# A change to a kernel

A Trainium2 kernel in Tile. Each change is traced through the code before it is run; then its result is given, and at the end why.

## The inputs

From the reference program:

~~~python
D_MODEL = 1024
BATCH = 1
SEQ = 2048
DEPTH = 1
W_RWKV = D_MODEL // 2
HD_RWKV = 64
H_RWKV = W_RWKV // HD_RWKV
LORA_DECAY = 32
LORA_ICLR = 32
LORA_GATE = 96
GN_EPS = 64e-5
W_GLA = D_MODEL - W_RWKV
DV_GLA = 128
H_GLA = W_GLA // DV_GLA
DK_GLA = DV_GLA // 2
LORA_GK = 16
GK_NORMALIZER = 16.0
GLA_CHUNK = 64
GLA_EPS = 1e-5
D_FF = ((8 * D_MODEL // 3 + 255) // 256) * 256
RMS_EPS = 1e-6
RWKV_SPLITS = (W_RWKV, W_RWKV, W_RWKV, LORA_DECAY, LORA_ICLR, LORA_GATE)
GLA_SPLITS = (H_GLA * DK_GLA, H_GLA * DK_GLA, W_GLA, W_GLA, LORA_GK)
D_RWKV_IN = sum(RWKV_SPLITS)
D_GLA_IN = sum(GLA_SPLITS)
D_IN = D_RWKV_IN + D_GLA_IN
kernel_name = "hymba_rwkv7_gla_swiglu"
_first_inputs = setup_inputs
_narrow_inputs = setup_inputs
~~~

The reference program's inputs, by name, type and shape:

~~~text
x: float32 [1, 2048, 1024]
rms1_g: float32 [1, 1024]
w_in: float32 [1, 1024, 3248]
mu_shift: float32 [1, 1696]
decay_base: float32 [1, 512]
decay_up: float32 [1, 32, 512]
iclr_base: float32 [1, 512]
iclr_up: float32 [1, 32, 512]
gate_up: float32 [1, 96, 512]
k_k: float32 [1, 512]
k_a: float32 [1, 512]
r_k: float32 [1, 8, 64]
lnx_w: float32 [1, 512]
lnx_b: float32 [1, 512]
gk_up: float32 [1, 16, 256]
gk_bias: float32 [1, 256]
gla_norm_g: float32 [1, 128]
w_out: float32 [1, 1024, 1024]
rms2_g: float32 [1, 1024]
ffn_gate: float32 [1, 1024, 2816]
ffn_up: float32 [1, 1024, 2816]
ffn_down: float32 [1, 2816, 1024]
final_g: float32 [1024]
~~~

## The kernel

This version passes the check below. Parts that the changes do not touch are left out, as marked.

~~~python
from contextlib import ExitStack
import heapq
import itertools
import math
import numpy as np
import concourse.bass as bass
import concourse.tile as tile
from concourse import mybir
F32 = mybir.dt.float32
F32R = mybir.dt.float32r
BF16 = mybir.dt.bfloat16
I32 = mybir.dt.int32
AF = mybir.ActivationFunctionType
ALU = mybir.AluOpType
PSUM = bass.MemoryType.PSUM
DRAM = bass.MemoryType.DRAM
D = 1024
KT = D // 128
D_FF = 2816
NF = D_FF // 128
BLK = 512
NCH = BLK // 64
NPR = BLK // 128
HP = 4
NZ = 26
CDEC = math.exp(-0.5)
RMS_EPS = 1e-6
GN_EPS = 64e-5
GLA_EPS = 1e-5
ZR, ZK, ZV, ZL, ZG, ZQ, ZKG, ZVG, ZOG = 0, 4, 8, 12, 13, 14, 16, 18, 22
V_MU, V_DB, V_IB, V_KK, V_KA, V_RK, V_LW, V_LB, V_GB, V_NG, V_G1 = 0, 14, 18, 22, 26, 30, 34, 38, 42, 44, 45
NV = 53
C_ID, C_MS, C_MI, C_CA, C_SEL, C_ONE, C_CEN, C_DEL = 0, 128, 192, 256, 384, 386, 514, 642
NC_ = 642 + 256
def const_block():
# ... lines 36 to 39 left out
    c[:, C_MS:C_MS + 64] = (p % 64)[:, None] < t[None, :]
    c[:, C_MI:C_MI + 64] = (p % 64)[:, None] <= t[None, :]
    same = (p // 64)[:, None] == (p // 64)[None, :]
    c[:, C_CA:C_CA + 128] = same & (p[:, None] <= p[None, :])
    c[:, C_SEL:C_SEL + 2] = (p // 64)[:, None] == np.arange(2)[None, :]
    c[:, C_ONE:C_ONE + 128] = same
    c[:, C_CEN:C_CEN + 128] = np.eye(128) - same / 64.0
# ... lines 47 to 49 left out
    c[:, C_DEL:C_DEL + 256] = d.reshape(128, 256)
    return c
class K:
    def __init__(self, tc, T, ins, out, mix_out=None):
        self.tc, self.nc, self.T, self.I, self.out = tc, tc.nc, T, ins, out
        self.mix_out = mix_out
    def build(self):
        tc, nc = self.tc, self.nc
        with ExitStack() as ctx:
            self.dram = ctx.enter_context(tc.tile_pool(name="dram", bufs=1, space=DRAM))
            self.mix = self.mix_out if self.mix_out is not None else \
                self.dram.tile([self.T // 128, 128, KT, 128], F32, name="mix")
            self.small = ctx.enter_context(tc.tile_pool(name="small", bufs=2))
            self.base = ctx.enter_context(tc.tile_pool(name="base", bufs=1))
            self.ident = self.base.tile([128, 128], F32, name="ident")
            nc.sync.dma_start(out=self.ident, in_=self.I["cst"][:, C_ID:C_ID + 128])
            with ExitStack() as a:
                self.phase_a(a)
            with ExitStack() as b:
                self.phase_b(b)
    def rsqrt(self, x, n, name, keep=None):
        nc = self.nc
        y = (keep or self.small).tile([128, n], F32, name=name + "_y", bufs=8 if keep else 2)
        t = self.small.tile([128, n], F32, name=name + "_t")
        nc.vector.tensor_scalar(out=y.bitcast(I32), in0=x.bitcast(I32), scalar1=1, scalar2=None,
                                op0=ALU.arith_shift_right)
        nc.vector.tensor_scalar(out=y.bitcast(I32), in0=y.bitcast(I32), scalar1=-1.0,
                                scalar2=float(0x5F3759DF), op0=ALU.mult, op1=ALU.add)
        for _ in range(3):
            nc.vector.tensor_tensor(out=t, in0=y, in1=y, op=ALU.mult)
            nc.vector.scalar_tensor_tensor(out=t, in0=t, scalar=-0.5, in1=x, op0=ALU.mult, op1=ALU.mult)
            nc.vector.scalar_tensor_tensor(out=y, in0=t, scalar=1.5, in1=y, op0=ALU.add, op1=ALU.mult)
        return y
    def row_scale(self, x, pool, tag, bufs, keep=None):
        nc = self.nc
        ss = self.small.tile([128, 2], F32, name="rn_ss")
        junk = pool.tile([128, 512], F32, name="rn_sq", tag=tag, bufs=bufs)
        for i in range(2):
            nc.scalar.activation(out=junk, in_=x[:, i * 512:i * 512 + 512], func=AF.Square, accum_out=ss[:, i:i + 1])
        s1 = self.small.tile([128, 1], F32, name="rn_s1")
        nc.vector.tensor_tensor(out=s1, in0=ss[:, 0:1], in1=ss[:, 1:2], op=ALU.add)
        nc.vector.tensor_scalar(out=s1, in0=s1, scalar1=1.0 / D, scalar2=RMS_EPS, op0=ALU.mult, op1=ALU.add)
        return self.rsqrt(s1, 1, "rn", keep)
    def to_channels(self, xs, g, nhi, nlo, j, pool, tag, bufs):
        nc = self.nc
        for half in range(KT // 4):
            ps = pool.tile([128, 4, 128], F32, name="tch", tag=tag, bufs=bufs)
            for k in range(4):
                kk = half * 4 + k
                nc.tensor.transpose(out=ps[:, k, :], in_=xs[:, kk * 128:(kk + 1) * 128], identity=self.ident)
            for k in range(4):
                kk = half * 4 + k
                h = nhi[:, kk, j * 128:(j + 1) * 128]
                l = nlo[:, kk, j * 128:(j + 1) * 128]
                nc.scalar.activation(out=h, in_=ps[:, k, :], func=AF.Copy, scale=g[:, kk:kk + 1])
                nc.vector.scalar_tensor_tensor(out=l, in0=ps[:, k, :], scalar=g[:, kk:kk + 1], in1=h.bitcast(F32),
                                               op0=ALU.mult, op1=ALU.subtract)
    def phase_a(self, ctx):
        tc, nc, I = self.tc, self.nc, self.I
        self.ca = ca = ctx.enter_context(tc.tile_pool(name="ca", bufs=1))
        self.s = ctx.enter_context(tc.tile_pool(name="s", bufs=2))
        self.pp = ctx.enter_context(tc.tile_pool(name="pp", bufs=1, space=PSUM))
        cst = ca.tile([128, NC_ - 128], F32, name="cst")
        nc.sync.dma_start(out=cst, in_=I["cst"][:, 128:])
        cv = lambda a, n: cst[:, a - 128:a - 128 + n]
        self.ms, self.mi, self.cau = cv(C_MS, 64), cv(C_MI, 64), cv(C_CA, 128)
        self.sel, self.one, self.cen = cv(C_SEL, 2), cv(C_ONE, 128), cv(C_CEN, 128)
        self.dlt = cv(C_DEL, 256)
        self.scn = ca.tile([128, NCH, 64], BF16, name="scn")
        nc.gpsimd.memset(self.scn, 1.0)
        nc.gpsimd.memset(self.scn[:, :, 0:1], 0.0)
        self.scn = self.scn.rearrange("p c t -> p (c t)")
        self.vec = vec = ca.tile([128, NV], F32, name="vec")
        nc.sync.dma_start(out=vec, in_=I["vec"])
        self.om = ca.tile([128, 14], F32, name="om")
        nc.vector.tensor_scalar(out=self.om, in0=vec[:, V_MU:V_MU + 14], scalar1=-1.0, scalar2=1.0,
                                op0=ALU.mult, op1=ALU.add)
        self.hv = ca.tile([128, NV], F32, name="hv")
        nc.vector.tensor_scalar(out=self.hv, in0=vec, scalar1=0.5, scalar2=None, op0=ALU.mult)
        self.oka = ca.tile([128, 4], F32, name="oka")
        nc.vector.tensor_scalar(out=self.oka, in0=self.hv[:, V_KA:V_KA + 4], scalar1=-1.0, scalar2=1.0,
                                op0=ALU.mult, op1=ALU.add)
        def stack(name, n, order):
            raw = self.s.tile([96, n], F32, name="wst_raw", tag="ta", bufs=5)
            for i in range(3):
                nc.sync.dma_start(out=raw[32 * i:32 * i + 32, :], in_=I[name])
            w = ca.tile([96, n], F32R, name="w_" + name)
            nc.scalar.copy(out=w, in_=raw)
            lo = slice(32 * order, 32 * order + 32)
            nc.vector.tensor_tensor(out=w[lo, :], in0=raw[lo, :], in1=w[lo, :].bitcast(F32), op=ALU.subtract)
            return w
        self.wd_s = stack("dup", 512, 1)
        self.wa_s = stack("iup", 512, 1)
        self.wgk_s = stack("gkup", 256, 2)
        self.wg = ca.tile([96, 512], F32, name="wg")
        nc.sync.dma_start(out=self.wg, in_=I["gup"])
        self.cr = ca.tile([128, 14], F32, name="cr")
        nc.gpsimd.memset(self.cr, 0.0)
        self.S = []
        for hp in range(HP):
            pair = [ca.tile([128, 128], F32, name=f"S{hp}_{i}") for i in range(2)]
            for t in pair:
                nc.gpsimd.memset(t, 0.0)
            self.S.append(pair)
        self.SG = []
        for j in range(2):
            t = ca.tile([128, 128], F32, name=f"SG{j}")
            nc.gpsimd.memset(t, 0.0)
            self.SG.append(t)
        self.Pm = []
        for i in range(2):
            t = ca.tile([128, NCH, 65], F32, name=f"Pm{i}")
            nc.gpsimd.memset(t[:, :, 0:1], 1.0)
            self.Pm.append(t)
        self.rkv, self.ab, self.gla, self.lo = {}, {}, {}, {}
        self.run()
    def run(self):
# ... lines 167 to 172 left out
        waiting = {}
        while q:
# ... lines 175 to 179 left out
            if isinstance(r, str):
                if r in self.done:
                    heapq.heappush(q, (max(t, self.done[r]), i, name, gen))
                else:
                    waiting.setdefault(r, []).append((t, i, name, gen))
            elif isinstance(r, tuple):
                self.done[r[0]] = t
# ... lines 187 to 193 left out
    def some(gen, n):
        while n:
            r = next(gen)
            if isinstance(r, float):
                n -= 1
            yield r
    def streams(self):
        nb = self.T // BLK
# ... lines 202 to 217 left out
        def sa():
            for b in range(nb):
                for hp in range(HP):
                    yield from self.stage_a(b, hp)
        def sa2():
            for b in range(nb):
                for hp in range(HP):
                    yield from self.stage_a2(b, hp)
        def sb():
            for b in range(nb):
                for hp in range(HP):
                    yield from self.stage_b(b, hp)
        def sg():
            for b in range(nb):
                for j in range(2):
                    yield from self.gmix(b, j)
        return [("b", sb()), ("a2", sa2()), ("a", sa()), ("g", sg()), ("z", zs())]
    def nstat(self, b):
        nc = self.nc
        rs = []
        for j in range(NPR):
            x = self.s.tile([128, D], F32, name="x", tag="b4", bufs=3)
            r0 = b * BLK + j * 128
            nc.sync.dma_start(out=x, in_=self.I["x"][r0:r0 + 128, :])
            rs.append(self.row_scale(x, self.pp, "ma", 2, self.s))
            yield 0.0
        self.lo["rs", b] = rs
    def nprep(self, b):
        nc = self.nc
        nh, nl = [], []
        rs = self.lo["rs", b]
        xb = self.I["x"][b * BLK:(b + 1) * BLK, :].rearrange("(j p) d -> p j d", p=128)
        for kp in range(KT // 2):
            x = self.s.tile([128, NPR, 256], F32, name="xk", tag="b4", bufs=3)
            nc.sync.dma_start(out=x, in_=xb[:, :, kp * 256:(kp + 1) * 256])
            for j in range(NPR):
                nc.vector.tensor_scalar(out=x[:, j, :], in0=x[:, j, :], scalar1=rs[j], scalar2=None, op0=ALU.mult)
            for i in range(2):
                k = kp * 2 + i
                ps = self.ma("tch", [128, BLK])
                for j in range(NPR):
                    nc.tensor.transpose(out=ps[:, j * 128:(j + 1) * 128], in_=x[:, j, i * 128:(i + 1) * 128],
                                        identity=self.ident)
                h = self.s.tile([128, BLK], F32R, name="nh", bufs=8)
                l = self.s.tile([128, BLK], F32R, name="nl", bufs=8)
                g = self.vec[:, V_G1 + k:V_G1 + k + 1]
                nc.scalar.activation(out=h, in_=ps, func=AF.Copy, scale=g)
                nc.vector.scalar_tensor_tensor(out=l, in0=ps, scalar=g, in1=h.bitcast(F32),
                                               op0=ALU.mult, op1=ALU.subtract)
                nh.append(h)
                nl.append(l)
            yield 0.5
        self.nh, self.nl = nh, nl
    def ma(self, name, shape):
        return self.pp.tile(shape, F32, name=name, tag="ma", bufs=2)
    def mb(self, name, shape):
        return self.pp.tile(shape, F32, name=name, tag="mb", bufs=2)
    def tz(self, name):
        return self.s.tile([128, BLK], F32, name=name, tag="tz", bufs=3)
    def ta(self, name):
        return self.s.tile([128, BLK], F32, name=name, tag="ta", bufs=5)
    def tb(self, name):
        return self.s.tile([128, BLK], F32, name=name, tag="tb", bufs=2)
    def tg(self, name):
        return self.s.tile([128, BLK], F32, name=name, tag="tg", bufs=2)
    def zmm(self, ct):
        nc = self.nc
        raw = self.s.tile([128, KT, 128], F32, name="w_raw", bufs=1)
        nc.sync.dma_start(out=raw, in_=self.I["win"][ct].rearrange("p (k c) -> p k c", k=KT))
        whi = self.s.tile([128, KT, 128], F32R, name="w_hi", bufs=2)
        wlo = self.s.tile([128, KT, 128], F32R, name="w_lo", bufs=2)
        nc.scalar.copy(out=whi, in_=raw)
        nc.gpsimd.tensor_tensor(out=wlo, in0=raw, in1=whi.bitcast(F32), op=ALU.subtract)
        ps = self.pp.tile([128, BLK], F32, name="zd", bufs=2)
# ... lines 292 to 296 left out
    def shift(self, ps, i, rows=128):
        nc = self.nc
        sh = self.s.tile([128, BLK + 1], F32, name="sh", bufs=1)
        nc.gpsimd.tensor_copy(out=sh[0:rows, 0:1], in_=self.cr[0:rows, i:i + 1])
        nc.scalar.activation(out=sh[0:rows, 1:], in_=ps[0:rows], func=AF.Copy,
                             scale=self.vec[0:rows, V_MU + i:V_MU + i + 1])
        nc.gpsimd.tensor_copy(out=self.cr[0:rows, i:i + 1], in_=sh[0:rows, BLK:BLK + 1])
        return sh
    def shifted(self, ps, i, o, rows=128):
        sh = self.shift(ps, i, rows)
        self.nc.vector.scalar_tensor_tensor(out=o[0:rows], in0=ps[0:rows], scalar=self.om[0:rows, i:i + 1],
                                            in1=sh[0:rows, 0:BLK], op0=ALU.mult, op1=ALU.add)
        return o
    ZT = 9.0
    def lora_l(self, b):
        nc = self.nc
        ps = self.zmm(ZL)
# ... lines 314 to 316 left out
        self.lo["dw", b] = self.s.tile([96, BLK], F32R, name="dw", bufs=1)
        self.lo["da", b] = self.s.tile([96, BLK], F32R, name="da", bufs=1)
        self.lo["dg", b] = self.s.tile([96, BLK], F32R, name="dg", bufs=1)
        for src, dst, same, lo in ((th[0:32], self.lo["dw", b], 0, 2), (t1[32:64], self.lo["da", b], 1, 2), (t1[64:96], self.lo["dg", b], 2, 1)):
# ... lines 321 to 326 left out
    def lora_g(self, b):
        nc = self.nc
        ps = self.zmm(ZG)
        t2 = self.shifted(ps, 13, self.tz("lor"), rows=96)
        self.lo["sg", b] = self.s.tile([96, BLK], F32, name="sg", bufs=1)
        nc.scalar.activation(out=self.lo["sg", b], in_=t2[0:96], func=AF.Tanh, scale=0.5)
        nc.vector.tensor_scalar(out=self.lo["sg", b], in0=self.lo["sg", b], scalar1=0.5, scalar2=0.5, op0=ALU.mult, op1=ALU.add)
        yield self.ZT
        yield (f"g{b}",)
    def rz(self, b, hp):
        nc = self.nc
        k = self.shifted(self.zmm(ZK + hp), 4 + hp, self.s.tile([128, BLK], F32, name="k", bufs=2))
        yield self.ZT
        r = self.shifted(self.zmm(ZR + hp), hp, self.s.tile([128, BLK], F32, name="r", bufs=2))
        yield self.ZT
        ps = self.zmm(ZV + hp)
        sh = self.shift(ps, 8 + hp)
        v = self.s.tile([128, NPR, 2, 64], F32, name="v", bufs=2)
# ... lines 345 to 354 left out
    def stage_a(self, b, hp):
# ... lines 356 to 363 left out
        hs = slice(hp * 128, (hp + 1) * 128)
# ... lines 365 to 368 left out
        nc.tensor.matmul(out=u, lhsT=self.wd_s[:, hs], rhs=self.lo["dw", b], start=True, stop=True)
# ... lines 370 to 372 left out
        nc.tensor.matmul(out=u, lhsT=self.wa_s[:, hs], rhs=self.lo["da", b], start=True, stop=True)
# ... lines 374 to 382 left out
        kk = self.ta("kk")
# ... lines 384 to 391 left out
        rin = self.small.tile([128, NPR, 2], F32, name="rin")
# ... lines 393 to 412 left out
        bk = s.tile([128, NPR, 4, 64], F32, name="bk", tag="b4", bufs=3)
        nc.vector.tensor_tensor(out=bk[:, :, 0:4:3, :], in0=p4(bh), in1=p4(pinv), op=ALU.mult)
        nc.vector.tensor_tensor(out=bk[:, :, 1:3, :], in0=p4(k2), in1=p4(pinv), op=ALU.mult)
        ar = s.tile([128, 2, BLK], F32, name="ar", bufs=2)
# ... lines 417 to 419 left out
        e = s.tile([128, 2, NCH, 64], F32, name="e", bufs=2)
        ra = []
        ar3 = ar.rearrange("p y (c t) -> p y c t", t=64)
        bkc = lambda c: bk[:, c // 2, (c % 2) * 2:(c % 2) * 2 + 2, :].rearrange("p x t -> p (x t)")
        for g in range(NCH // 4):
            rg = s.tile([128, 2, 4, 64], F32, name="ra", bufs=4)
# ... lines 426 to 438 left out
        bkt = []
        for g in range(2):
# ... lines 441 to 443 left out
            t = s.tile([128, 4, 128], F32, name="bkt", bufs=3)
# ... lines 445 to 451 left out
        uv = []
        for g in range(2):
            t = s.tile([128, 2, 2, 128], F32, name="uv", bufs=3)
# ... lines 455 to 464 left out
        bv = s.tile([128, BLK], F32, name="bv", bufs=2)
# ... lines 466 to 471 left out
    def stage_a2(self, b, hp):
        nc, s = self.nc, self.s
        yield f"a1{b}.{hp}"
        Pm, ar, e, ra, bkt, uv, bv = self.ab.pop((b, hp))
        R = s.tile([128, NPR, 2, 2, 64], F32, name="R", bufs=2)
# ... lines 477 to 479 left out
        nc.scalar.copy(out=R[:, :, 0].rearrange("p a h d -> p a (h d)"), in_=atp)
        ln = s.tile([128, 32, 32], F32, name="ln", bufs=1)
# ... lines 482 to 493 left out
        nc.scalar.copy(out=R[:, :, 1], in_=upp)
        lm = s.tile([128, 32, 8], F32, name="lm", bufs=1)
        nc.gpsimd.tensor_copy(out=lm, in_=self.dlt.rearrange("p (k i) -> p k i", i=8))
        lt = s.tile([128, 32, 8], F32, name="lt", bufs=1)
# ... lines 498 to 504 left out
        ui = s.tile([128, 8, 32], F32, name="ui", bufs=1)
        nc.vector.transpose(out=ui.rearrange("p a (i x) -> p i x a", x=4), in_=lm.rearrange("p k i -> p i k"))
        yield 0.5
        X = R
# ... lines 509 to 511 left out
        def each(ps, g, f):
            for i in range(2):
                for h in range(2):
                    for par in range(2):
                        f(ps, i, 2 * g + i, h, par)
# ... lines 517 to 544 left out
        wt = s.tile([128, BLK], F32, name="wt", bufs=1)
        nc.scalar.copy(out=wt, in_=wtp.rearrange("p a t -> p (a t)"))
# ... lines 547 to 549 left out
    def stage_b(self, b, hp):
        nc, s = self.nc, self.s
        yield f"a2{b}.{hp}"
        Pm, ar, ra, bkt, uv, X, wt, bv = self.ab.pop((b, hp))
        col = lambda base: self.vec[:, base + hp:base + hp + 1]
        hs = slice(hp * 128, (hp + 1) * 128)
        yp = self.pp.tile([128, NPR, 128], F32, name="yp", bufs=1)
        S = self.S[hp]
        for c in range(NCH):
# ... lines 559 to 562 left out
            ch = self.pp.tile([128, 2, 128], F32, name="ch", bufs=1)
# ... lines 564 to 566 left out
            st = s.tile([128, 128], F32, name="st", bufs=1)
# ... lines 568 to 580 left out
        va = self.small.tile([128, 2 * NPR], F32, name="va")
# ... lines 582 to 584 left out
        rs = self.rsqrt(va, 2 * NPR, "gn")
# ... lines 586 to 598 left out
        nc.tensor.matmul(out=gp, lhsT=self.wg[:, hs], rhs=self.lo["sg", b], start=True, stop=True)
# ... lines 600 to 604 left out
    def store_mix(self, b, k, m):
        t0 = b * NPR
        self.nc.sync.dma_start(out=self.mix[t0:t0 + NPR, :, k, :].rearrange("j p c -> p j c"),
                               in_=m.rearrange("p (j c) -> p j c", c=128))
    def glaz(self, b, j):
# ... lines 610 to 612 left out
        nc.tensor.matmul(out=u, lhsT=self.wgk_s[:, j * 128:(j + 1) * 128], rhs=self.lo["dg", b], start=True, stop=True)
# ... lines 614 to 625 left out
        pc = self.small.tile([128, NCH], F32, name="gpc", bufs=2)
        nc.gpsimd.tensor_copy(out=pc.unsqueeze(2), in_=c3(eb)[:, :, 63:64])
        ps = self.zmm(ZQ + j)
        q = s.tile([128, BLK], F32, name="gq", bufs=1)
        nc.vector.scalar_tensor_tensor(out=q, in0=ps, scalar=0.125, in1=eb, op0=ALU.mult, op1=ALU.mult)
        yield self.ZT
        ps = self.zmm(ZKG + j)
        k = s.tile([128, BLK], F32, name="gkk", bufs=1)
        nc.vector.tensor_tensor(out=k, in0=ps, in1=m, op=ALU.mult)
        yield self.ZT
        V = s.tile([128, 2, NPR, 128], F32, name="gV", bufs=1)
# ... lines 637 to 647 left out
        for h in range(2):
            ps = self.zmm(ZOG + 2 * j + h)
            so = s.tile([128, BLK], F32, name="gso", bufs=2)
# ... lines 651 to 655 left out
    def gmix(self, b, jj):
# ... lines 657 to 659 left out
        SG = self.SG[jj]
        kp = self.mb("gkp", [128, NPR, 128])
# ... lines 662 to 664 left out
        nc.scalar.copy(out=kt, in_=kp)
# ... lines 666 to 674 left out
        SS = s.tile([128, NCH, 128], F32, name="gss", bufs=1)
        nc.gpsimd.tensor_copy(out=SS[:, 0, :], in_=SG)
        yield 3.0
        for c in range(NCH):
            st = s.tile([128, 128], F32, name="gst", bufs=1)
# ... lines 680 to 684 left out
        for h in range(2):
# ... lines 686 to 701 left out
            yield 3.0
            sq = self.tg("gsq")
            nc.scalar.activation(out=sq, in_=op.rearrange("p a v -> p (a v)"), func=AF.Square)
            va = self.small.tile([128, NPR], F32, name="gva")
            nc.vector.tensor_reduce(out=va, in_=sq.rearrange("p (a v) -> p a v", v=128), op=ALU.add,
                                    axis=mybir.AxisListType.X)
            nc.vector.tensor_scalar(out=va, in0=va, scalar1=1.0 / 128, scalar2=GLA_EPS, op0=ALU.mult, op1=ALU.add)
            rs = self.rsqrt(va, NPR, "gr")
            yield 3.0
            on = self.tg("gon")
            nc.vector.tensor_tensor(out=on.rearrange("p (a v) -> p a v", v=128), in0=op,
                                    in1=rs.unsqueeze(2).to_broadcast([128, NPR, 128]), op=ALU.mult)
            otp = self.mb("gotp", [128, BLK])
            for i in range(NPR):
                nc.tensor.transpose(out=otp[:, i * 128:(i + 1) * 128], in_=on[:, i * 128:(i + 1) * 128],
                                    identity=self.ident)
            yield 2.0
            yield f"go{b}.{jj}.{h}"
            so = self.gla.pop((b, jj, h))
            m = self.tg("gm")
            nc.vector.scalar_tensor_tensor(out=m, in0=otp, scalar=self.hv[:, V_NG:V_NG + 1], in1=so,
                                           op0=ALU.mult, op1=ALU.mult)
            self.store_mix(b, HP + 2 * jj + h, m)
            yield 1.0
    def phase_b(self, ctx):
        tc, nc, I, T = self.tc, self.nc, self.I, self.T
        HT = min(1024, T)
        NT = HT // 128
        NB = HT // 512
        cb = ctx.enter_context(tc.tile_pool(name="cb", bufs=1))
        u = ctx.enter_context(tc.tile_pool(name="u", bufs=1))
        pp = ctx.enter_context(tc.tile_pool(name="pb", bufs=1, space=PSUM))
        g2 = cb.tile([128, KT], F32, name="g2")
        nc.sync.dma_start(out=g2, in_=I["g2"])
        hs1 = self.dram.tile([T - HT if T > HT else 128, D], F32, name="hs1")
        def split(src, name):
            raw = u.tile([128, 1024], F32, name="raw", bufs=3)
            nc.sync.dma_start(out=raw, in_=src)
            hi = u.tile([128, 1024], F32R, name=name + "h", tag="W", bufs=16)
            lo = u.tile([128, 1024], F32R, name=name + "l", tag="W", bufs=16)
            nc.scalar.copy(out=hi, in_=raw)
            nc.vector.tensor_tensor(out=lo, in0=raw, in1=hi.bitcast(F32), op=ALU.subtract)
            return hi, lo
        def new_n2():
            return [u.tile([128, KT, HT], F32R, name=n, bufs=1) for n in ("n2h", "n2l")]
        wo = [split(I["wout"][k * 128:(k + 1) * 128, :], "wo") for k in range(KT)]
        n2 = new_n2()
        H = []
        for t in range(T // 128):
            raw = u.tile([128, KT, 128], F32, name="raw", bufs=3)
            nc.sync.dma_start(out=raw, in_=self.mix[t])
            mh = u.tile([128, KT, 128], F32R, name="mh", tag="hid", bufs=5)
            ml = u.tile([128, KT, 128], F32R, name="ml", tag="hid", bufs=5)
            nc.scalar.copy(out=mh, in_=raw)
            nc.vector.tensor_tensor(out=ml, in0=raw, in1=mh.bitcast(F32), op=ALU.subtract)
            if t < NT:
                h = u.tile([128, D], F32, name="h", bufs=8)
            else:
                h = u.tile([128, D], F32, name="hx", tag="hid", bufs=5)
            nc.sync.dma_start(out=h, in_=I["x"][t * 128:(t + 1) * 128, :])
            for d in range(2):
                ps = pp.tile([128, 512], F32, name="dn", bufs=3)
                ds = slice(d * 512, d * 512 + 512)
                for k in range(KT):
                    nc.tensor.matmul(out=ps, lhsT=mh[:, k, :], rhs=wo[k][0][:, ds], start=(k == 0), stop=False)
                    nc.tensor.matmul(out=ps, lhsT=mh[:, k, :], rhs=wo[k][1][:, ds], start=False, stop=False)
                    nc.tensor.matmul(out=ps, lhsT=ml[:, k, :], rhs=wo[k][0][:, ds], start=False, stop=(k == KT - 1))
                nc.vector.tensor_tensor(out=h[:, ds], in0=ps, in1=h[:, ds], op=ALU.add)
            if t < NT:
                H.append(h)
                hn = u.tile([128, D], F32, name="hn", bufs=1)
                rs = self.row_scale(h, pp, "tp", 1)
                nc.vector.tensor_scalar(out=hn, in0=h, scalar1=rs, scalar2=None, op0=ALU.mult)
                self.to_channels(hn, g2, n2[0], n2[1], t, pp, "tp", 1)
            else:
                nc.sync.dma_start(out=hs1[(t - NT) * 128:(t - NT + 1) * 128, :], in_=h)
        for half in range(T // HT):
            if half:
                n2 = new_n2()
                for t in range(NT):
                    hr = u.tile([128, D], F32, name="raw", bufs=3)
                    nc.sync.dma_start(out=hr, in_=hs1[t * 128:(t + 1) * 128, :])
                    rs = self.row_scale(hr, pp, "tp", 1)
                    nc.vector.tensor_scalar(out=hr, in0=hr, scalar1=rs, scalar2=None, op0=ALU.mult)
                    self.to_channels(hr, g2, n2[0], n2[1], t, pp, "tp", 1)
                H = []
                for t in range(NT):
                    h = u.tile([128, D], F32, name="h", bufs=8)
                    nc.sync.dma_start(out=h, in_=hs1[t * 128:(t + 1) * 128, :])
                    H.append(h)
            for g in range(NF // 2):
                hid, wd = [], []
                for f in (2 * g, 2 * g + 1):
                    wg = split(I["wg"][f], "wg")
                    wu = split(I["wu"][f], "wu")
                    hh = u.tile([128, HT], F32R, name="hh", tag="hid", bufs=5)
                    hl = u.tile([128, HT], F32R, name="hl", tag="hid", bufs=5)
                    for nb in range(NB):
                        ts = slice(nb * 512, nb * 512 + 512)
                        gps = pp.tile([128, 512], F32, name="gps", bufs=2)
                        ups = pp.tile([128, 512], F32, name="ups", bufs=2)
                        for w, ps in ((wg, gps), (wu, ups)):
                            for k in range(KT):
                                ks = slice(k * 128, (k + 1) * 128)
                                nc.tensor.matmul(out=ps, lhsT=w[0][:, ks], rhs=n2[0][:, k, ts],
                                                 start=(k == 0), stop=False)
                                nc.tensor.matmul(out=ps, lhsT=w[0][:, ks], rhs=n2[1][:, k, ts],
                                                 start=False, stop=False)
                                nc.tensor.matmul(out=ps, lhsT=w[1][:, ks], rhs=n2[0][:, k, ts],
                                                 start=False, stop=(k == KT - 1))
                        sg = u.tile([128, 512], F32, name="sg", bufs=2)
                        nc.scalar.activation(out=sg, in_=gps, func=AF.Silu)
                        nc.vector.tensor_tensor(out=sg, in0=sg, in1=ups, op=ALU.mult)
                        nc.scalar.copy(out=hh[:, ts], in_=sg)
                        nc.vector.tensor_tensor(out=hl[:, ts], in0=sg, in1=hh[:, ts].bitcast(F32), op=ALU.subtract)
                    hid.append((hh, hl))
                    wd.append(split(I["wd"][f * 128:(f + 1) * 128, :], "wd"))
                for t in range(NT):
                    ts = slice(t * 128, (t + 1) * 128)
                    for d in range(2):
                        ds = slice(d * 512, d * 512 + 512)
                        ps = pp.tile([128, 512], F32, name="dn", bufs=3)
                        for i in range(2):
                            nc.tensor.matmul(out=ps, lhsT=hid[i][0][:, ts], rhs=wd[i][0][:, ds],
                                             start=(i == 0), stop=False)
                            nc.tensor.matmul(out=ps, lhsT=hid[i][0][:, ts], rhs=wd[i][1][:, ds],
                                             start=False, stop=False)
                            nc.tensor.matmul(out=ps, lhsT=hid[i][1][:, ts], rhs=wd[i][0][:, ds],
                                             start=False, stop=(i == 1))
                        nc.vector.tensor_tensor(out=H[t][:, ds], in0=ps, in1=H[t][:, ds], op=ALU.add)
            gbf = u.tile([128, D], F32, name="gbf", tag="hid", bufs=5)
            nc.sync.dma_start(out=gbf, in_=I["gf"].partition_broadcast(128))
            for t in range(NT):
                o = u.tile([128, D], F32, name="o", tag="raw", bufs=3)
                rs = self.row_scale(H[t], pp, "tp", 1)
                nc.vector.scalar_tensor_tensor(out=o, in0=H[t], scalar=rs, in1=gbf, op0=ALU.mult, op1=ALU.mult)
                r0 = half * HT + t * 128
                nc.sync.dma_start(out=self.out[r0:r0 + 128, :], in_=o)
def layout(inp):
    a = {k: np.asarray(v) for k, v in inp.items()}
    x = a["x"][0]
    w = a["w_in"][0]
    tiles = []
    def cols(*rng):
        t = np.zeros((D, 128), np.float32)
        o = 0
        for lo, n in rng:
            t[:, o:o + n] = w[:, lo:lo + n]
            o += n
        tiles.append(t)
    for i in range(12):
        cols((i * 128, 128))
    cols((1536, 64), (3232, 16))
    cols((1600, 96))
    for i in range(12):
        cols((1696 + i * 128, 128))
    win = np.ascontiguousarray(np.stack(tiles).reshape(NZ, KT, 128, 128).transpose(0, 2, 1, 3)).reshape(NZ, 128, D)
    vec = np.zeros((128, NV), np.float32)
    mu = a["mu_shift"][0]
    vec[:, 0:12] = mu[:1536].reshape(12, 128).T
    vec[0:64, 12] = mu[1536:1600]
    vec[0:96, 13] = mu[1600:1696]
    for o, n in ((V_DB, "decay_base"), (V_IB, "iclr_base"), (V_KK, "k_k"), (V_KA, "k_a"), (V_RK, "r_k"),
                 (V_LW, "lnx_w"), (V_LB, "lnx_b")):
        vec[:, o:o + 4] = a[n][0].reshape(4, 128).T
    vec[:, V_GB:V_GB + 2] = a["gk_bias"][0].reshape(2, 128).T
    vec[:, V_NG] = a["gla_norm_g"][0]
    vec[:, V_G1:V_G1 + KT] = a["rms1_g"][0].reshape(KT, 128).T
    gkup = np.zeros((32, 256), np.float32)
    gkup[0:16] = a["gk_up"][0]
    ff = lambda m: np.ascontiguousarray(m.reshape(KT, 128, NF, 128).transpose(2, 1, 0, 3)).reshape(NF, 128, D)
    c = np.ascontiguousarray
    return {
        "x": c(x), "win": win, "vec": vec, "cst": const_block(),
        "g2": c(a["rms2_g"][0].reshape(KT, 128).T), "gf": c(a["final_g"]),
        "dup": c(a["decay_up"][0]), "iup": c(a["iclr_up"][0]), "gup": c(a["gate_up"][0]), "gkup": gkup,
        "wout": c(a["w_out"][0]), "wg": ff(a["ffn_gate"][0]), "wu": ff(a["ffn_up"][0]), "wd": c(a["ffn_down"][0]),
    }
def kernel(x, rms1_g, w_in, mu_shift, decay_base, decay_up, iclr_base, iclr_up, gate_up, k_k, k_a, r_k,
# ... lines 881 to 889 left out
    ins = {n: nc.dram_tensor("in_" + n, v.shape, mybir.dt.from_np(v.dtype), kind="ExternalInput").ap()
           for n, v in arrays.items()}
    T = arrays["x"].shape[0]
    out = nc.dram_tensor("out_0", (T, D), F32, kind="ExternalOutput").ap()
# ... lines 894 to 898 left out
~~~

## The check

Each version is built for the chip and then run in the instruction-level simulator with its race detector on. The run must end, and the outputs must be finite and agree with the reference within bounds. A version can fail by a data race, a semaphore race, a deadlock, NaN or inf, wrong values, a read of memory that it has not written, or a refusal by the build. The simulator fills memory that was never written with NaN and refuses most reads of bytes that still belong to an earlier tile. Tile gives a tile its slot at its first write; tiles of one tag take their slots in the order in which the code first writes them, while other ready work may be reordered; a deadlock over slots is found when the kernel is built.

## Change 1, to the kernel above

~~~diff
--- before.py
+++ after.py
@@ -63,13 +63,11 @@
             self.base = ctx.enter_context(tc.tile_pool(name="base", bufs=1))
             self.ident = self.base.tile([128, 128], F32, name="ident")
             nc.sync.dma_start(out=self.ident, in_=self.I["cst"][:, C_ID:C_ID + 128])
-            with ExitStack() as a:
-                self.phase_a(a)
-            with ExitStack() as b:
-                self.phase_b(b)
+            self.phase_a(ctx)
+            self.phase_b()
     def rsqrt(self, x, n, name, keep=None):
         nc = self.nc
-        y = (keep or self.small).tile([128, n], F32, name=name + "_y", bufs=8 if keep else 2)
+        y = (keep or self.small).tile([128, n], F32, name=name + "_y", bufs=16 if keep else 2)
         t = self.small.tile([128, n], F32, name=name + "_t")
         nc.vector.tensor_scalar(out=y.bitcast(I32), in0=x.bitcast(I32), scalar1=1, scalar2=None,
                                 op0=ALU.arith_shift_right)
@@ -80,30 +78,18 @@
             nc.vector.scalar_tensor_tensor(out=t, in0=t, scalar=-0.5, in1=x, op0=ALU.mult, op1=ALU.mult)
             nc.vector.scalar_tensor_tensor(out=y, in0=t, scalar=1.5, in1=y, op0=ALU.add, op1=ALU.mult)
         return y
-    def row_scale(self, x, pool, tag, bufs, keep=None):
+    def row_scale(self, x, junk, keep=None):
         nc = self.nc
         ss = self.small.tile([128, 2], F32, name="rn_ss")
-        junk = pool.tile([128, 512], F32, name="rn_sq", tag=tag, bufs=bufs)
         for i in range(2):
             nc.scalar.activation(out=junk, in_=x[:, i * 512:i * 512 + 512], func=AF.Square, accum_out=ss[:, i:i + 1])
+        return self.row_rs(ss, keep)
+    def row_rs(self, ss, keep=None):
+        nc = self.nc
         s1 = self.small.tile([128, 1], F32, name="rn_s1")
         nc.vector.tensor_tensor(out=s1, in0=ss[:, 0:1], in1=ss[:, 1:2], op=ALU.add)
         nc.vector.tensor_scalar(out=s1, in0=s1, scalar1=1.0 / D, scalar2=RMS_EPS, op0=ALU.mult, op1=ALU.add)
         return self.rsqrt(s1, 1, "rn", keep)
-    def to_channels(self, xs, g, nhi, nlo, j, pool, tag, bufs):
-        nc = self.nc
-        for half in range(KT // 4):
-            ps = pool.tile([128, 4, 128], F32, name="tch", tag=tag, bufs=bufs)
-            for k in range(4):
-                kk = half * 4 + k
-                nc.tensor.transpose(out=ps[:, k, :], in_=xs[:, kk * 128:(kk + 1) * 128], identity=self.ident)
-            for k in range(4):
-                kk = half * 4 + k
-                h = nhi[:, kk, j * 128:(j + 1) * 128]
-                l = nlo[:, kk, j * 128:(j + 1) * 128]
-                nc.scalar.activation(out=h, in_=ps[:, k, :], func=AF.Copy, scale=g[:, kk:kk + 1])
-                nc.vector.scalar_tensor_tensor(out=l, in0=ps[:, k, :], scalar=g[:, kk:kk + 1], in1=h.bitcast(F32),
-                                               op0=ALU.mult, op1=ALU.subtract)
     def phase_a(self, ctx):
         tc, nc, I = self.tc, self.nc, self.I
         self.ca = ca = ctx.enter_context(tc.tile_pool(name="ca", bufs=1))
@@ -133,7 +119,7 @@
             raw = self.s.tile([96, n], F32, name="wst_raw", tag="ta", bufs=5)
             for i in range(3):
                 nc.sync.dma_start(out=raw[32 * i:32 * i + 32, :], in_=I[name])
-            w = ca.tile([96, n], F32R, name="w_" + name)
+            w = self.s.tile([96, n], F32R, name="w_" + name, bufs=1)
             nc.scalar.copy(out=w, in_=raw)
             lo = slice(32 * order, 32 * order + 32)
             nc.vector.tensor_tensor(out=w[lo, :], in0=raw[lo, :], in1=w[lo, :].bitcast(F32), op=ALU.subtract)
@@ -239,7 +225,7 @@
             x = self.s.tile([128, D], F32, name="x", tag="b4", bufs=3)
             r0 = b * BLK + j * 128
             nc.sync.dma_start(out=x, in_=self.I["x"][r0:r0 + 128, :])
-            rs.append(self.row_scale(x, self.pp, "ma", 2, self.s))
+            rs.append(self.row_scale(x, self.ma("rn_sq", [128, 512]), self.s))
             yield 0.0
         self.lo["rs", b] = rs
     def nprep(self, b):
@@ -252,14 +238,15 @@
             nc.sync.dma_start(out=x, in_=xb[:, :, kp * 256:(kp + 1) * 256])
             for j in range(NPR):
                 nc.vector.tensor_scalar(out=x[:, j, :], in0=x[:, j, :], scalar1=rs[j], scalar2=None, op0=ALU.mult)
+            h2 = self.s.tile([128, 2, BLK], F32R, name="nh", bufs=4)
+            l2 = self.s.tile([128, 2, BLK], F32R, name="nl", bufs=4)
             for i in range(2):
                 k = kp * 2 + i
                 ps = self.ma("tch", [128, BLK])
                 for j in range(NPR):
                     nc.tensor.transpose(out=ps[:, j * 128:(j + 1) * 128], in_=x[:, j, i * 128:(i + 1) * 128],
                                         identity=self.ident)
-                h = self.s.tile([128, BLK], F32R, name="nh", bufs=8)
-                l = self.s.tile([128, BLK], F32R, name="nl", bufs=8)
+                h, l = h2[:, i], l2[:, i]
                 g = self.vec[:, V_G1 + k:V_G1 + k + 1]
                 nc.scalar.activation(out=h, in_=ps, func=AF.Copy, scale=g)
                 nc.vector.scalar_tensor_tensor(out=l, in0=ps, scalar=g, in1=h.bitcast(F32),
@@ -723,120 +710,155 @@
                                            op0=ALU.mult, op1=ALU.mult)
             self.store_mix(b, HP + 2 * jj + h, m)
             yield 1.0
-    def phase_b(self, ctx):
-        tc, nc, I, T = self.tc, self.nc, self.I, self.T
+    SEQ = {
+        "W": [("nh", 4)] * 4 + [("nl", 4)] * 4 + [("w_hi", 2)] * 2 + [("w_lo", 2)] * 2 + [("gV", 1)],
+        "W2": [("gss", 1), ("e", 2), ("R", 2)],
+        "raw": [("w_raw", 1)] + [("b4", 3)] * 3,
+        "H": [("gss", 1), ("ln", 1)] + [("ar", 2)] * 2 + [("e", 2)] * 2 + [("R", 2)] * 2,
+        "n2": [("ra", 4)] * 4 + [("k", 2)] * 2 + [("r", 2)] * 2 + [("v", 2)] * 2 + [("ta", 5)] * 5 + [("gq", 1),
+               ("gkk", 1)] + [("gso", 2)] * 2 + [("tg", 2)] * 2 + [("bkt", 3)] * 3 + [("uv", 3)] * 3
+              + [("tb", 2)] * 2 + [("bv", 2)] * 2 + [("wt", 1)],
+        "hid": [("tz", 3)] * 3 + [("dg", 1), ("dw", 1), ("da", 1), ("sh", 1), ("sg", 1)],
+        "act": [("w_dup", 1), ("w_iup", 1)],
+        "dn": [("zd", 2), ("zd", 2), ("ch", 1), ("yp", 1)],
+    }
+    def bt(self, cls, name, shape, dtype=F32):
+        seq = self.SEQ[cls]
+        i = self.nb_[cls] = self.nb_.get(cls, -1) + 1
+        tag, bufs = seq[i % len(seq)]
+        return (self.pp if cls == "dn" else self.s).tile(shape, dtype, name=name, tag=tag, bufs=bufs)
+    def split(self, src, name, cls="W"):
+        nc = self.nc
+        raw = self.bt("raw", "raw", [128, 1024])
+        nc.sync.dma_start(out=raw, in_=src)
+        hi = self.bt(cls, name + "h", [128, 1024], F32R)
+        lo = self.bt(cls, name + "l", [128, 1024], F32R)
+        nc.scalar.copy(out=hi, in_=raw)
+        nc.vector.tensor_tensor(out=lo, in0=raw, in1=hi.bitcast(F32), op=ALU.subtract)
+        return hi, lo
+    def phase_b(self):
+        nc, I, T = self.nc, self.I, self.T
+        self.nb_ = {}
         HT = min(1024, T)
         NT = HT // 128
         NB = HT // 512
-        cb = ctx.enter_context(tc.tile_pool(name="cb", bufs=1))
-        u = ctx.enter_context(tc.tile_pool(name="u", bufs=1))
-        pp = ctx.enter_context(tc.tile_pool(name="pb", bufs=1, space=PSUM))
-        g2 = cb.tile([128, KT], F32, name="g2")
+        g2 = self.base.tile([128, KT], F32, name="g2")
         nc.sync.dma_start(out=g2, in_=I["g2"])
-        hs1 = self.dram.tile([T - HT if T > HT else 128, D], F32, name="hs1")
-        def split(src, name):
-            raw = u.tile([128, 1024], F32, name="raw", bufs=3)
-            nc.sync.dma_start(out=raw, in_=src)
-            hi = u.tile([128, 1024], F32R, name=name + "h", tag="W", bufs=16)
-            lo = u.tile([128, 1024], F32R, name=name + "l", tag="W", bufs=16)
-            nc.scalar.copy(out=hi, in_=raw)
-            nc.vector.tensor_tensor(out=lo, in0=raw, in1=hi.bitcast(F32), op=ALU.subtract)
-            return hi, lo
-        def new_n2():
-            return [u.tile([128, KT, HT], F32R, name=n, bufs=1) for n in ("n2h", "n2l")]
-        wo = [split(I["wout"][k * 128:(k + 1) * 128, :], "wo") for k in range(KT)]
-        n2 = new_n2()
-        H = []
+        hs = self.dram.tile([T, D], F32, name="hs")
+        rs, n2 = {}, {}
+        def prep(half, nb):
+            r0 = half * HT + nb * 512
+            hb = hs[r0:r0 + 512, :].rearrange("(j p) d -> p j d", p=128)
+            for kp in range(KT // 2):
+                x = self.bt("raw", "hk", [128, 4, 256])
+                nc.sync.dma_start(out=x, in_=hb[:, :, kp * 256:(kp + 1) * 256])
+                for j in range(4):
+                    r = rs[r0 // 128 + j]
+                    if j % 2:
+                        nc.scalar.activation(out=x[:, j, :], in_=x[:, j, :], func=AF.Copy, scale=r)
+                    else:
+                        nc.vector.tensor_scalar(out=x[:, j, :], in0=x[:, j, :], scalar1=r, scalar2=None, op0=ALU.mult)
+                for i in range(2):
+                    k = kp * 2 + i
+                    ps = self.ma("tcn", [128, 512])
+                    for j in range(4):
+                        nc.tensor.transpose(out=ps[:, j * 128:(j + 1) * 128], in_=x[:, j, i * 128:(i + 1) * 128],
+                                            identity=self.ident)
+                    h = self.bt("n2", "n2h", [128, 512], F32R)
+                    l = self.bt("n2", "n2l", [128, 512], F32R)
+                    g = g2[:, k:k + 1]
+                    nc.scalar.activation(out=h, in_=ps, func=AF.Copy, scale=g)
+                    nc.vector.scalar_tensor_tensor(out=l, in0=ps, scalar=g, in1=h.bitcast(F32),
+                                                   op0=ALU.mult, op1=ALU.subtract)
+                    n2[nb, k] = (h, l)
+        wo = [self.split(I["wout"][k * 128:(k + 1) * 128, :], "wo", "W" if k < 6 else "W2") for k in range(KT)]
         for t in range(T // 128):
-            raw = u.tile([128, KT, 128], F32, name="raw", bufs=3)
+            raw = self.bt("raw", "raw", [128, KT, 128])
             nc.sync.dma_start(out=raw, in_=self.mix[t])
-            mh = u.tile([128, KT, 128], F32R, name="mh", tag="hid", bufs=5)
-            ml = u.tile([128, KT, 128], F32R, name="ml", tag="hid", bufs=5)
-            nc.scalar.copy(out=mh, in_=raw)
-            nc.vector.tensor_tensor(out=ml, in0=raw, in1=mh.bitcast(F32), op=ALU.subtract)
-            if t < NT:
-                h = u.tile([128, D], F32, name="h", bufs=8)
-            else:
-                h = u.tile([128, D], F32, name="hx", tag="hid", bufs=5)
+            mh, ml = [], []
+            for i in range(2):
+                a = raw[:, i * 4:i * 4 + 4, :]
+                mh.append(self.bt("hid", "mh", [128, 4, 128], F32R))
+                ml.append(self.bt("hid", "ml", [128, 4, 128], F32R))
+                nc.scalar.copy(out=mh[i], in_=a)
+                nc.vector.tensor_tensor(out=ml[i], in0=a, in1=mh[i].bitcast(F32), op=ALU.subtract)
+            h = self.bt("raw", "hx", [128, D])
             nc.sync.dma_start(out=h, in_=I["x"][t * 128:(t + 1) * 128, :])
+            ss = self.small.tile([128, 2], F32, name="rn_ss")
             for d in range(2):
-                ps = pp.tile([128, 512], F32, name="dn", bufs=3)
+                ps = self.pp.tile([128, 512], F32, name="op", tag="zd", bufs=2)
                 ds = slice(d * 512, d * 512 + 512)
                 for k in range(KT):
-                    nc.tensor.matmul(out=ps, lhsT=mh[:, k, :], rhs=wo[k][0][:, ds], start=(k == 0), stop=False)
-                    nc.tensor.matmul(out=ps, lhsT=mh[:, k, :], rhs=wo[k][1][:, ds], start=False, stop=False)
-                    nc.tensor.matmul(out=ps, lhsT=ml[:, k, :], rhs=wo[k][0][:, ds], start=False, stop=(k == KT - 1))
+                    a, l = mh[k // 4][:, k % 4, :], ml[k // 4][:, k % 4, :]
+                    nc.tensor.matmul(out=ps, lhsT=a, rhs=wo[k][0][:, ds], start=(k == 0), stop=False)
+                    nc.tensor.matmul(out=ps, lhsT=a, rhs=wo[k][1][:, ds], start=False, stop=False)
+                    nc.tensor.matmul(out=ps, lhsT=l, rhs=wo[k][0][:, ds], start=False, stop=(k == KT - 1))
                 nc.vector.tensor_tensor(out=h[:, ds], in0=ps, in1=h[:, ds], op=ALU.add)
-            if t < NT:
+                nc.scalar.activation(out=raw[:, 0:4, :].rearrange("p k c -> p (k c)"), in_=h[:, ds], func=AF.Square,
+                                     accum_out=ss[:, d:d + 1])
+            nc.sync.dma_start(out=hs[t * 128:(t + 1) * 128, :], in_=h)
+            rs[t] = self.row_rs(ss, self.s)
+            if t % 4 == 3 and t < NT:
+                prep(0, t // 4)
+        for half in range(T // HT):
+            H = []
+            for t in range(NT):
+                h = self.bt("H", "h", [128, D])
+                nc.sync.dma_start(out=h, in_=hs[half * HT + t * 128:half * HT + (t + 1) * 128, :])
                 H.append(h)
-                hn = u.tile([128, D], F32, name="hn", bufs=1)
-                rs = self.row_scale(h, pp, "tp", 1)
-                nc.vector.tensor_scalar(out=hn, in0=h, scalar1=rs, scalar2=None, op0=ALU.mult)
-                self.to_channels(hn, g2, n2[0], n2[1], t, pp, "tp", 1)
-            else:
-                nc.sync.dma_start(out=hs1[(t - NT) * 128:(t - NT + 1) * 128, :], in_=h)
-        for half in range(T // HT):
-            if half:
-                n2 = new_n2()
-                for t in range(NT):
-                    hr = u.tile([128, D], F32, name="raw", bufs=3)
-                    nc.sync.dma_start(out=hr, in_=hs1[t * 128:(t + 1) * 128, :])
-                    rs = self.row_scale(hr, pp, "tp", 1)
-                    nc.vector.tensor_scalar(out=hr, in0=hr, scalar1=rs, scalar2=None, op0=ALU.mult)
-                    self.to_channels(hr, g2, n2[0], n2[1], t, pp, "tp", 1)
-                H = []
-                for t in range(NT):
-                    h = u.tile([128, D], F32, name="h", bufs=8)
-                    nc.sync.dma_start(out=h, in_=hs1[t * 128:(t + 1) * 128, :])
-                    H.append(h)
             for g in range(NF // 2):
-                hid, wd = [], []
-                for f in (2 * g, 2 * g + 1):
-                    wg = split(I["wg"][f], "wg")
-                    wu = split(I["wu"][f], "wu")
-                    hh = u.tile([128, HT], F32R, name="hh", tag="hid", bufs=5)
-                    hl = u.tile([128, HT], F32R, name="hl", tag="hid", bufs=5)
+                last = g == NF // 2 - 1
+                hid, wd = {}, []
+                for f in range(2):
+                    wg = self.split(I["wg"][2 * g + f], "wg")
+                    wu = self.split(I["wu"][2 * g + f], "wu")
                     for nb in range(NB):
-                        ts = slice(nb * 512, nb * 512 + 512)
-                        gps = pp.tile([128, 512], F32, name="gps", bufs=2)
-                        ups = pp.tile([128, 512], F32, name="ups", bufs=2)
+                        gps = self.ma("gps", [128, 512])
+                        ups = self.mb("ups", [128, 512])
                         for w, ps in ((wg, gps), (wu, ups)):
                             for k in range(KT):
                                 ks = slice(k * 128, (k + 1) * 128)
-                                nc.tensor.matmul(out=ps, lhsT=w[0][:, ks], rhs=n2[0][:, k, ts],
-                                                 start=(k == 0), stop=False)
-                                nc.tensor.matmul(out=ps, lhsT=w[0][:, ks], rhs=n2[1][:, k, ts],
-                                                 start=False, stop=False)
-                                nc.tensor.matmul(out=ps, lhsT=w[1][:, ks], rhs=n2[0][:, k, ts],
-                                                 start=False, stop=(k == KT - 1))
-                        sg = u.tile([128, 512], F32, name="sg", bufs=2)
+                                h, l = n2[nb, k]
+                                nc.tensor.matmul(out=ps, lhsT=w[0][:, ks], rhs=h, start=(k == 0), stop=False)
+                                nc.tensor.matmul(out=ps, lhsT=w[0][:, ks], rhs=l, start=False, stop=False)
+                                nc.tensor.matmul(out=ps, lhsT=w[1][:, ks], rhs=h, start=False, stop=(k == KT - 1))
+                        sg = self.bt("act", "sgu", [128, 512])
                         nc.scalar.activation(out=sg, in_=gps, func=AF.Silu)
                         nc.vector.tensor_tensor(out=sg, in0=sg, in1=ups, op=ALU.mult)
-                        nc.scalar.copy(out=hh[:, ts], in_=sg)
-                        nc.vector.tensor_tensor(out=hl[:, ts], in0=sg, in1=hh[:, ts].bitcast(F32), op=ALU.subtract)
-                    hid.append((hh, hl))
-                    wd.append(split(I["wd"][f * 128:(f + 1) * 128, :], "wd"))
+                        hh = self.bt("hid", "hh", [128, 512], F32R)
+                        hl = self.bt("hid", "hl", [128, 512], F32R)
+                        nc.scalar.copy(out=hh, in_=sg)
+                        nc.vector.tensor_tensor(out=hl, in0=sg, in1=hh.bitcast(F32), op=ALU.subtract)
+                        hid[f, nb] = (hh, hl)
+                    wd.append(self.split(I["wd"][(2 * g + f) * 128:(2 * g + f + 1) * 128, :], "wd"))
+                if last:
+                    if (half + 1) * HT < T:
+                        for nb in range(NB):
+                            prep(half + 1, nb)
+                    gbf = self.bt("W", "gbf", [128, D])
+                    nc.sync.dma_start(out=gbf, in_=I["gf"].partition_broadcast(128))
                 for t in range(NT):
-                    ts = slice(t * 128, (t + 1) * 128)
+                    ts = slice((t % 4) * 128, (t % 4 + 1) * 128)
+                    if last:
+                        o = self.bt("raw", "o", [128, D])
+                        ss = self.small.tile([128, 2], F32, name="rn_ss")
                     for d in range(2):
                         ds = slice(d * 512, d * 512 + 512)
-                        ps = pp.tile([128, 512], F32, name="dn", bufs=3)
-                        for i in range(2):
-                            nc.tensor.matmul(out=ps, lhsT=hid[i][0][:, ts], rhs=wd[i][0][:, ds],
-                                             start=(i == 0), stop=False)
-                            nc.tensor.matmul(out=ps, lhsT=hid[i][0][:, ts], rhs=wd[i][1][:, ds],
-                                             start=False, stop=False)
-                            nc.tensor.matmul(out=ps, lhsT=hid[i][1][:, ts], rhs=wd[i][0][:, ds],
-                                             start=False, stop=(i == 1))
+                        ps = self.bt("dn", "dn", [128, 512])
+                        for f in range(2):
+                            hh, hl = hid[f, t // 4]
+                            nc.tensor.matmul(out=ps, lhsT=hh[:, ts], rhs=wd[f][0][:, ds], start=(f == 0), stop=False)
+                            nc.tensor.matmul(out=ps, lhsT=hh[:, ts], rhs=wd[f][1][:, ds], start=False, stop=False)
+                            nc.tensor.matmul(out=ps, lhsT=hl[:, ts], rhs=wd[f][0][:, ds], start=False, stop=(f == 1))
                         nc.vector.tensor_tensor(out=H[t][:, ds], in0=ps, in1=H[t][:, ds], op=ALU.add)
-            gbf = u.tile([128, D], F32, name="gbf", tag="hid", bufs=5)
-            nc.sync.dma_start(out=gbf, in_=I["gf"].partition_broadcast(128))
-            for t in range(NT):
-                o = u.tile([128, D], F32, name="o", tag="raw", bufs=3)
-                rs = self.row_scale(H[t], pp, "tp", 1)
-                nc.vector.scalar_tensor_tensor(out=o, in0=H[t], scalar=rs, in1=gbf, op0=ALU.mult, op1=ALU.mult)
-                r0 = half * HT + t * 128
-                nc.sync.dma_start(out=self.out[r0:r0 + 128, :], in_=o)
+                        if last:
+                            nc.scalar.activation(out=o[:, ds], in_=H[t][:, ds], func=AF.Square,
+                                                 accum_out=ss[:, d:d + 1])
+                    if last:
+                        r = self.row_rs(ss)
+                        nc.vector.scalar_tensor_tensor(out=o, in0=H[t], scalar=r, in1=gbf, op0=ALU.mult, op1=ALU.mult)
+                        r0 = half * HT + t * 128
+                        nc.sync.dma_start(out=self.out[r0:r0 + 128, :], in_=o)
 def layout(inp):
     a = {k: np.asarray(v) for k, v in inp.items()}
     x = a["x"][0]
~~~

### Trace

1. The diff, in order:
- `build`: `phase_a(ctx)` then `phase_b()`, so the phase A pools `s`, `ca`, `pp` now stay open to the end.
- `rsqrt`: kept `_y` tiles go from 8 to 16 bufs.
- `row_scale`: takes `junk` from the caller; `row_rs` is split off; `to_channels` is removed.
- `stack`: `w_...` moves from `ca` to `s`, with bufs=1.
- `nstat`: passes an `ma` PSUM tile as `junk`.
- `nprep`: `nh`/`nl` become `[128, 2, BLK]` with bufs=4.
- `SEQ`/`bt`: phase B tiles borrow phase A tags in rotation, one counter per class.
- `split`: a method with class `W` or `W2`.
- `phase_b`: DRAM `hs` for all T rows, `prep`, the out-projection loop, the H reload, the FFN loop, and the last group with its output fused in.

2. Does holding the phase A pools overflow SBUF? `nh` was 8 x 2 KiB and is now 4 x 4 KiB, the same. `w_dup` and the others move between two pools that are open together. `rn_y` gains eight one-column tiles, and `g2` has 8 columns. Borrowed tiles are no larger than their tags: `e` is 2·8·64·4 = 4096 bytes, `R` is 4·2·2·64·4 = 4096, `gss` is 8·128·4 = 4096, `ln` is 32·32·4 = 4096, and `b4` holds 1024 floats. The `hid` tags hold 512 columns or more (`sh` has 513). Growth is small, and the phase B pools `cb`, `u` and `pb` are gone. The full sum cannot be formed with the omitted lines.

3. PSUM: `ma` 2, `mb` 2, `zd` 2, `ch` 1, `yp` 1 make 8 banks, which matches the Trainium skill's PSUM page (8 banks of 2 KiB per partition). The `dn` class puts a 512-column fp32 tile in `ch`, whose phase A tile is 1 KiB; the padding to a bank covers the difference. No extra bank is needed.

4. Kept scales: `nstat` makes four per block, four blocks, 16 in all. Phase B makes `rs[0]` to `rs[15]`, also 16. `rs[8..15]` live until `prep(1, nb)`, and `rs[0..7]` until `prep(0, nb)`. Sixteen slots hold all of the second set. The unkept `row_rs(ss)` uses two `small` slots and is consumed at once.

5. Rotation length against live tiles, class by class.
- `n2`: 4+2+2+2+5+1+1+2+2+3+3+2+2+1 = 32 entries. The two `prep` calls of a half make 2·8·2 = 32 tiles, all live through the FFN. This is an exact fit.
- `H`: gss, ln, ar, ar, e, e, R, R = 8 entries, against NT = 8 live tiles. Exact.
- `hid`: 3+5 = 8 entries. One group has f 2 x nb 2 x (hh, hl) = 8; one `t` of the out-projection takes 4. Both fit.
- `raw`: 4 entries. Per `t`, `raw` and `hx` take two, and `prep` takes four short-lived ones. These release in code order.
- `W`: 4+4+2+2+1 = 13 entries. A group takes 2·(2+2+2) = 12.

6. The out-projection weights use two classes: `"W" if k < 6 else "W2"`. For k = 0..5, `split` takes 12 `W` tiles, indices 0 to 11, one per slot (nh x4, nl x4, w_hi x2, w_lo x2). All stay live through the whole t loop, and the 12 slots hold them.

For k = 6 and 7, `split` takes `hi` and `lo` each, so four `W2` tiles. The list is `"W2": [("gss", 1), ("e", 2), ("R", 2)]`, with three entries. By hand with `i = self.nb_.get(cls, -1) + 1` and `seq[i % len(seq)]`:
- k=6 hi: i=0, tag `gss`, bufs 1.
- k=6 lo: i=1, tag `e`, bufs 2.
- k=7 hi: i=2, tag `R`, bufs 2.
- k=7 lo: i=3, 3 % 3 = 0, tag `gss`, bufs 1 again.

Could the bufs figures in the tuples save this, e and R having two slots each? `bt` picks the tag strictly by index and takes each entry once per turn, so the second slots of `e` and `R` are not offered to the fourth tile. It asks for the single `gss` slot.

7. When does that slot come free? `wo[6][0]` holds it. Its readers are `rhs=wo[k][0][:, ds]` for k=6, in every `t` from 0 to 15 and d 0 and 1. The first is t=0, d=0; the last is t=15, d=1. The release of `wo[6][0]` depends on all its accessors, so the first write of `wo[7][1]` (the `nc.vector.tensor_tensor(out=lo, ...)` of the k=7 split) must come after the k=6 matmuls of t=15.

Who needs `wo[7][1]`? At t=0, d=0, k=7: `nc.tensor.matmul(out=ps, lhsT=a, rhs=wo[k][1][:, ds], ...)`. It cannot start before that write. The accumulation of t=0 therefore never finishes, and `h[:, ds]`, which reads `ps`, is not produced.

8. Could t=15's k=6 matmuls be scheduled ahead, freeing `gss`? `ps` has tag `zd` with bufs=2. The tiles of t=0 hold both slots, and their release needs the vector adds, which need the k=7 matmuls. The `ps` of t=1 needs one of those slots, and so on to t=15. `mh`/`ml` tell the same story: 8 `hid` slots cover two values of t. So t=15 cannot reach its k=6 matmul until t=0 is done. The cycle is: `wo[7][1]` write -> release of `wo[6][0]` -> t=15 matmuls -> `zd` slot of t=0 -> t=0 k=7 matmul -> `wo[7][1]` write. Nothing in phase A breaks it: the earlier `gss` holders come before and are read only by `gmix`.

9. Remaining places. `prep` reads `hs` rows written by DMA in the same block of four t, `hs[t*128...]`, and Tile tracks DRAM tiles. `raw[:, 0:4, :]` is reused as junk for the Square after its split copies have read it, which Tile orders. `activation(... scale=r)` takes a `[128, 1]` operand, legal on ScalarE. In the last group `prep(half + 1, nb)` writes new `n2` tiles after that half's gate and up matmuls are issued, so the releases come first in code order. `gbf` is the thirteenth `W` tile of that group, beside 12 others. No further stop appears there. The hidden lines of `stage_a`, `gmix` and the rest are not needed for the finding.

10. Weighing: the only fault found is the `W2` rotation of three entries for four tiles that are live together, and it holds on every schedule. No data value is reached beyond it. The builder finds slot cycles while scheduling, so the forecast is a deadlock reported during the build.

Verdict before the run: it deadlocks (chance of passing: 3 in 100).

### Result

The version deadlocked.

~~~text
DeadlockException: Deadlock detected!
Tile raw_12632 (needed by I-12633, InstDMACopy from kernel.py::777) is waiting for a slot of tag 'w_raw' of pool 's' (bufs=1); all of that tag's slots are held by raw_12464.
Tile wol_12461 (needed by I-12463, InstTensorTensor from kernel.py::737) is waiting for a slot of tag 'gss' of pool 's' (bufs=1); all of that tag's slots are held by woh_12454.
Tile hx_12558 (needed by I-12559, InstDMACopy from kernel.py::786) is waiting for a slot of tag 'b4' of pool 's' (bufs=3); all of that tag's slots are held by hx_12474, raw_12458, raw_12548.
Tile op_12561 (needed by I-12562, InstMatmult from kernel.py::793) is waiting for a slot of tag 'zd' of pool 'pp' (bufs=2); all of that tag's slots are held by op_12477, op_12504.
If the tiles on a line above must be live at the same time, raise bufs= for their tag or give some of them another tag.
  line 916, in kernel: with tile.TileContext(nc) as tc:
~~~

## Trying a fix

Steps 6 to 8 found this: wol_12461 is wo[7][1], refused tag 'gss' by woh_12454, which is wo[6][0]; the 'w_raw', 'b4' and 'zd' lines follow from it. W2 needs a fourth slot, and tag 'e', with bufs=2 and 4096 bytes, has one spare.

~~~diff
--- before.py
+++ after.py
@@ -713,5 +713,5 @@
     SEQ = {
         "W": [("nh", 4)] * 4 + [("nl", 4)] * 4 + [("w_hi", 2)] * 2 + [("w_lo", 2)] * 2 + [("gV", 1)],
-        "W2": [("gss", 1), ("e", 2), ("R", 2)],
+        "W2": [("gss", 1), ("e", 2), ("e", 2), ("R", 2)],
         "raw": [("w_raw", 1)] + [("b4", 3)] * 3,
         "H": [("gss", 1), ("ln", 1)] + [("ar", 2)] * 2 + [("e", 2)] * 2 + [("R", 2)] * 2,
~~~

Four entries give the four W2 weights separate slots through t=15, so wo[7][1] no longer waits for wo[6][0]. No space is added, since the second slot of 'e' exists already. The H tiles that share these tags come after the out-projection in code order, and prep(0, ...) uses neither. The risk left is a second fault behind the first, in the FFN rotation or likely in left-out lines; the printed counts fit. Chance of passing: 90 in 100.

The patched version passed the check.

The pass confirms that a fourth `W2` entry ends the deadlock, and that no second fault lay behind it under this check; the patched version was not run on a chip. The words "`W2` needs a fourth slot" are loose: its three tags already had five slots, and what was missing was an entry that leads the fourth tile to a free one. The patch cures the fault: it uses a slot that already exists and gives up no part of the change. By the same count a second `("R", 2)` entry would be another place to mend; it was not tried.

## Why change 1 failed

Tiles that must be live together need a slot each: the rule rests on slots being held until the last use, and the message shows it at work. Before the change, phase B had its own pool `u`, where tag `W` with `bufs=16` held the hi and lo of all eight `wo` weights exactly.

On a chip. The build stops while the instructions are being ordered, so no program exists and nothing reaches a chip.

The trace in hindsight. The forecast was right, and by the true cause: step 6 decided it, showing that the fourth live tile wraps to `gss`, which has one slot, and steps 7 and 8 closed the cycle through `zd`.

Step 7 slips with "The first is t=0, d=0": `split` itself reads hi first, in `in1=hi.bitcast(F32)`. Step 9 slips with "in the same block of four t": that holds for `prep(0, t // 4)`, but `prep(half + 1, nb)` reads rows stored earlier, at t = 8 to 15. Neither touches the finding.

Step 8's remark that `gss` is "read only by `gmix`" leans on left-out lines. The patched version's pass supports the fits of steps 3 to 5, since its patch touches `W2` alone.

To carry over. When tiles are taken from a rotation of borrowed tags, count, for each tag, the tiles live together that the rotation sends to it against its `bufs`. Among the tiles of one rotation, a second slot helps only if the rotation comes to that tag again while the first is held, by a second entry or by the wrap to the start of the list.
